# A change to a kernel

A Trainium2 kernel in raw Bass. Each change is traced through the code before it is run; then its result is given, and at the end why.

## The inputs

From the reference program:

~~~python
D_MODEL = 2048
BATCH = 1
SEQ = 256
DEPTH = 1
D_MIX = D_MODEL
D_ATTN = D_MIX // 2
D_SSM = D_MIX - D_ATTN
QK_HEAD_DIM = 64
V_HEAD_DIM = 2 * QK_HEAD_DIM
N_ATTN_HEADS = D_ATTN // V_HEAD_DIM
D_QK = 2 * N_ATTN_HEADS * QK_HEAD_DIM
SSM_GROUP = 16
N_SSM_GROUPS = D_SSM // SSM_GROUP
SSM_STATE = 64
D_IN = 2 * D_QK + D_ATTN + D_SSM
D_FF = ((8 * D_MODEL // 3) + 255) // 256 * 256
CONV_WIDTH = 3
N_BUCKETS = 32
MAX_DISTANCE = 128
Q_BLOCK = 128
EPS = 1e-6
DT_MIN = 1e-3
DT_MAX = 1e-1
kernel_name = "hymba_style_diffattn_s5_convffn_layer"
_drawn_inputs = setup_inputs
def setup_inputs(seed: int = 0) -> dict:
    key = jax.random.key(seed)
    ks = jax.random.split(key, 26)
    nrm = lambda k, shape, s: jax.random.normal(k, shape, jnp.float32) * s
    L, G, P, Hc = DEPTH, N_SSM_GROUPS, SSM_STATE, SSM_GROUP
    n_idx = jnp.arange(P, dtype=jnp.float32)
    return {
        "x": nrm(ks[0], (BATCH, SEQ, D_MODEL), 1.0),
        "ln_pre_mix": 1.0 + nrm(ks[1], (L, D_MODEL), 0.02),
        "ln_post_mix": 1.0 + nrm(ks[2], (L, D_MODEL), 0.02),
        "ln_pre_ffn": 1.0 + nrm(ks[3], (L, D_MODEL), 0.02),
        "ln_post_ffn": 1.0 + nrm(ks[4], (L, D_MODEL), 0.02),
        "w_in": nrm(ks[5], (L, D_MODEL, D_IN), D_MODEL ** -0.5),
        "lam_q1": nrm(ks[6], (L, QK_HEAD_DIM), 0.1),
        "lam_k1": nrm(ks[7], (L, QK_HEAD_DIM), 0.1),
        "lam_q2": nrm(ks[8], (L, QK_HEAD_DIM), 0.1),
        "lam_k2": nrm(ks[9], (L, QK_HEAD_DIM), 0.1),
        "attn_sub_norm": 1.0 + nrm(ks[10], (L, V_HEAD_DIM), 0.02),
        "rel_bias": nrm(ks[11], (N_BUCKETS, N_ATTN_HEADS), 0.5),
        "ssm_a_re": -0.5 + nrm(ks[12], (L, G, P), 0.01),
        "ssm_a_im": math.pi * n_idx + nrm(ks[13], (L, G, P), 0.01),
        "ssm_log_dt": jax.random.uniform(ks[14], (L, G), jnp.float32,
                                         math.log(DT_MIN), math.log(DT_MAX)),
        "ssm_b_re": nrm(ks[15], (L, G, P, Hc), (2 * Hc) ** -0.5),
        "ssm_b_im": nrm(ks[16], (L, G, P, Hc), (2 * Hc) ** -0.5),
        "ssm_c_re": nrm(ks[17], (L, G, Hc, P), (2 * P) ** -0.5),
        "ssm_c_im": nrm(ks[18], (L, G, Hc, P), (2 * P) ** -0.5),
        "ssm_d": nrm(ks[19], (L, G, Hc), 1.0),
        "ssm_w_glu": nrm(ks[20], (L, D_SSM, 2 * D_SSM), D_SSM ** -0.5),
        "w_out": nrm(ks[21], (L, D_MIX, D_MODEL), D_MIX ** -0.5),
        "w_up": nrm(ks[22], (L, D_MODEL, 2 * D_FF), D_MODEL ** -0.5),
        "conv_w": nrm(ks[23], (L, CONV_WIDTH, 1, 2 * D_FF), CONV_WIDTH ** -0.5),
        "conv_b": nrm(ks[24], (L, 2 * D_FF), 0.02),
        "w_down": nrm(ks[25], (L, D_FF, D_MODEL), D_FF ** -0.5),
    }
def setup_inputs(seed=0):
    import zlib
    import numpy as np
    out = dict(_drawn_inputs(seed))
    spreads = {}
    factors = {'ln_post_mix': 3.376,
     'ln_pre_ffn': 3.549,
     'ln_post_ffn': 17.308,
     'lam_q1': 2.789,
     'lam_k2': 8.0,
     'attn_sub_norm': 3.286,
     'ssm_a_re': 64.0,
     'ssm_a_im': 24.144,
     'ssm_log_dt': 24.936,
     'ssm_b_re': 34.256,
     'ssm_b_im': 33.832,
     'ssm_c_re': 34.432,
     'ssm_c_im': 33.848,
     'conv_b': 3.431}
    for name, (base, spread) in spreads.items():
        noise = np.random.default_rng([zlib.crc32(name.encode()), seed]).standard_normal(out[name].shape)
        drawn = base * np.exp(spread * noise) if base else spread * noise
        out[name] = __import__('jax').numpy.asarray(drawn.astype(out[name].dtype))
    for name, factor in factors.items():
        out[name] = (out[name] * factor).astype(out[name].dtype)
    return out
~~~

## The kernel

This version passes the check below. Parts that the changes do not touch are left out, as marked.

~~~python
import math
from contextlib import ExitStack
import concourse.bass as bass
from concourse import mybir
F32 = mybir.dt.float32
F32R = mybir.dt.float32r
ALU = mybir.AluOpType
ACT = mybir.ActivationFunctionType
AX = mybir.AxisListType
P = 128
D = 2048
T = 256
TT = T // P
KT = D // P
# ... lines 15 to 18 left out
NT = G // 2
PAIRS = NT // 2
M = T // 2
UT = D_SSM // P
DFF = 5632
CH = 512
CK = 4
CHUNK = CK * CH
UNITS_FFN = DFF // CH
# ... lines 28 to 30 left out
BAND = T + P
LAMBDA_INIT = 0.8 - 0.6 * math.exp(-0.3 * 0)
NEG = -1e30
# ... lines 34 to 39 stand in the diff
MAGIC16 = 1.5 * 2 ** 7
INV2PI = 1.0 / (2 * math.pi)
PI_A = 6.28125
# ... lines 43 to 48 left out
        self.sem, self.n = sem, 0
    def add(self, ins):
        ins.then_inc(self.sem, 1)
        self.n += 1
        return self.n
def build(nc, x, ln_pre_mix, ln_post_mix, ln_pre_ffn, ln_post_ffn, w_in, lam_q1, lam_k1, lam_q2, lam_k2,
# ... lines 55 to 57 left out
    with ExitStack() as ctx:
        def sb(name, shape, dt=F32):
            return ctx.enter_context(nc.sbuf_tensor(name, shape, dt))
        def sem(name):
            return ctx.enter_context(nc.semaphore(name))
        raw = sb("raw", [P, RING, CHUNK])
        w_hi = sb("w_hi", [P, RING, CHUNK], F32R)
# ... lines 65 to 77 stand in the diff
        sq4 = sb("sq4", [P, 4])
        heads_stat = sb("heads_stat", [P, 3, HEADS * TT])
        sm = sb("sm", [P, 2, 5, 2, 2])
        ssmp = sb("ssmp", [P, 24, NT])
        lamt = sb("lamt", [1, 4, DH])
        lamj = sb("lamj", [1, DH])
        lams = sb("lams", [1, 6])
        lam_col = sb("lam_col", [P, 1])
        gain_o = sb("gain_o", [P, 1])
        ps = ctx.enter_context(nc.psum_tensor("ps", [P, 8, 512], F32))
        def area(a, n):
            return arena[:, a:a + n]
        x_nat = area(0, 4096).rearrange("p (t d) -> p t d", t=TT)
# ... lines 91 to 96 left out
        CS = [area(10240 + 1024 * a, 1024).rearrange("p (i e h) -> p i e h", i=NT, e=2) for a in (0, 1)]
        band = area(8192, 3072).rearrange("p (h c) -> p h c", h=HEADS)
        onehot = arena[0:NB + 1, 8192:8192 + BAND]
        bandrow = arena[0:HEADS, 8576:8576 + BAND]
        relb = arena[0:NB + 1, 8960:8960 + HEADS]
        b_diag = [area(4096 + 1024 * a, 1024).rearrange("p (i e h) -> p i e h", i=NT, e=2) for a in (0, 1)]
        c_nat = [area(6144 + 1024 * a, 1024).rearrange("p (j e q) -> p j e q", j=UT, e=2) for a in (0, 1)]
        TMP = 12288
        junk = area(TMP, 2048)
        b_nat = [area(TMP + 2048 + 512 * a, 512).rearrange("p (i h) -> p i h", i=NT) for a in (0, 1)]
        b_prod = [area(TMP + 3072 + 512 * a, 512).rearrange("p (i h) -> p i h", i=NT) for a in (0, 1)]
# ... lines 108 to 114 stand in the diff
        cs_prod = [area(3072, 1024), area(TMP + 3072, 1024)]
        BT2 = [res[:, 1024 * a:1024 * a + 1024].rearrange("p (j q) -> p j q", j=UT) for a in (0, 1)]
        CS2 = [res[:, 2048 + 1024 * a:3072 + 1024 * a].rearrange("p (i c) -> p i c", i=NT) for a in (0, 1)]
        tab = [area(TMP + 4 * M * a, 4 * M).rearrange("p (f x) -> p f x", f=2) for a in (0, 1)]
        ph_a = area(TMP + 1024, 2 * M)
        ph_k = area(TMP + 1280, 2 * M)
        ph_f = [area(TMP + 1536 + 2 * M * a, 2 * M) for a in (0, 1)]
        rot_c = area(TMP + 2048, 4 * M).rearrange("p (a x) -> p a x", a=2)
        rot_s = area(TMP + 2560, 4 * M).rearrange("p (a x) -> p a x", a=2)
# ... lines 124 to 129 stand in the diff
        attT = [area(TMP + 2304 + 384 * a, 384) for a in (0, 1)]
        gate = area(TMP + 3072, 1024).rearrange("p (m t) -> p m t", t=T)
        junk_h = area(TMP + 4096, P)
        heads_out = area(0, 2048).rearrange("p (a c) -> p a c", c=P)
        xn2 = area(0, 4096).rearrange("p (t d) -> p t d", t=TT)
        gain_ffn = area(4096, D)
        hT = area(0, FT * T).rearrange("p (k t) -> p k t", k=FT)
        ca = [area(11264 + 1024 * a, 1024).rearrange("p (m t) -> p m t", m=4) for a in (0, 1)]
        gain = area(13312, D)
        big = area(15360, D)
# ... lines 140 to 143 left out
        split_used = sem("split_used")
        pool_lo = sem("pool_lo")
        x_in = [sem("x_in0"), sem("x_in1")]
# ... lines 147 to 153 stand in the diff
        pool_op = sem("pool_op")
        rows_ready = sem("rows_ready")
        sq_done, std_done, rstd_done = sem("sq_done"), sem("std_done"), sem("rstd_done")
        xn_ready = sem("xn_ready")
        turn_done = sem("turn_done")
        xh_ready = sem("xh_ready")
        xs_ready = sem("xs_ready")
# ... lines 161 to 170 left out
        phase_ready = sem("phase_ready")
        tab_abs, tab_ready = sem("tab_abs"), sem("tab_ready")
        bu_done = sem("bu_done")
# ... lines 174 to 181 stand in the diff
        sc_done, sc_read = sem("sc_done"), sem("sc_read")
        sm_op = sem("sm_op")
        neg_ready, exp_done = sem("neg_ready"), sem("exp_done")
# ... lines 185 to 202 left out
        def chunk_source(c):
            if c < C_QK:
                return win_d[:, CK * (c % 4):CK * (c % 4) + CK, 3072 + CH * (c // 4):3072 + CH * (c // 4) + CH]
            if c < C_V:
                u = (c - C_QK) // 4
                return win_d[:, CK * (c % 4):CK * (c % 4) + CK, CH * u:CH * u + CH]
            if c < C_GLU:
                half, quarter = V_ORDER[c - C_V]
                return win_d[:, CK * quarter:CK * quarter + CK, 2048 + CH * half:2048 + CH * half + CH]
            if c < C_OUT:
                u, half = divmod(c - C_GLU, 2)
                return wglu_d[:, CK * half:CK * half + CK, CH * u:CH * u + CH]
            return wout_d[OUT_ORDER[c - C_OUT]]
        def nth(n, t):
# ... lines 217 to 226 stand in the diff
            return ps[:, 2 * (unit % 2) + m // 2, T * (m % 2):T * (m % 2) + T]
        def acc_all(unit):
            return ps[:, 2 * (unit % 2):2 * (unit % 2) + 2, :].rearrange("p b (m t) -> p (b m) t", t=T)
# ... lines 230 to 235 left out
        def split_after(p):
            first = lambda n: C_QK + 3 + (0 if n == 0 else 1 + SSM_STEP * (n - 1) // 4)
            return range(first(p), min(first(p + 1), C_V + 6))
        RE_IM = (("re", "im", ALU.subtract), ("im", "re", ALU.add))
# ... lines 240 to 242 left out
        def _(sp):
            def load(dst, src, s):
                sp.dma_start(dst, src).then_inc(s, 16)
            def chunk(c):
                if c >= RING:
# ... lines 248 to 254 stand in the diff
            load(rows[0:32, :], ssm_a_re[0].rearrange("(i e) p -> i (e p)", e=2), rows_in)
            load(rows[32:64, :], ssm_a_im[0].rearrange("(i e) p -> i (e p)", e=2), rows_in)
            load(ldt2[64:96, :], ssm_log_dt[0].rearrange("(i e) -> i e", e=2), rows_in)
            chunk(1)
            load(rows2[0:8, :], ssm_d[0].rearrange("(k g) h -> k (g h)", k=UT), rows2_in)
            load(rows2[8:9, :], attn_sub_norm[0:1, :], rows2_in)
            load(rows_conv[0:2 * FT, 0:3, :], conv_w[0].rearrange("w o (k p) -> k (w o) p", p=P), conv_in)
            load(rows_conv[0:2 * FT, 3, :], conv_b[0].rearrange("(k p) -> k p", p=P), conv_in)
            load(arena[0:NB, 8960:8960 + HEADS], rel_bias, rel_in)
            load(onehot, bucket_onehot, rel_in)
            chunk(2)
            for n, lv in enumerate((lam_q1, lam_k1, lam_q2, lam_k2)):
                load(lamt[0:1, n, :], lv[0:1, :], lam_in)
            chunk(3)
            for a, cw in enumerate((ssm_c_re, ssm_c_im)):
# ... lines 270 to 276 stand in the diff
                chunk(c)
                if c == C_GLU + 4:
                    sp.wait_ge(y_out, UT)
                    for t in range(TT):
                        load(x1[:, t, :], x_d[t], res_in)
                if c == C_OUT + 6:
                    sp.wait_ge(ho_in, 4)
                    load(gain, ln_post_mix[0:1, :].to_broadcast([P, D]), gain1_in)
                    load(gain_ffn, ln_pre_ffn[0:1, :].to_broadcast([P, D]), gain_ffn_in)
            with sp.Fori(0, UNITS_FFN) as i:
                for j in range(8):
                    sp.wait_ge(lo_ready, i * 8 + (C_UP + j - RING + 1))
                    src = wup_d[:, CK * (j % 4):CK * (j % 4) + CK, bass.ds(i * CH + DFF * (j // 4), CH)]
                    sp.dma_start(grid(raw, j % RING), src).then_inc(raw_in[j % RING], 16)
            sp.wait_ge(out_gained, 2 * TT)
            sp.dma_start(gain, ln_post_ffn[0:1, :].to_broadcast([P, D])).then_inc(gain2_in, 16)
            with sp.Fori(0, FT // RING) as i:
                for j in range(RING):
                    sp.wait_ge(lo_ready, i * RING + (C_DOWN + j - RING + 1))
                    sp.dma_start(raw[:, j:j + 1, :], wdown_d[:, bass.ds(i * RING + j, 1), :])\
                        .then_inc(raw_in[j], 16)
            sp.wait_ge(out_sum, 6)
            load(out_d[0], x1[:, 0, :], out_done)
            for q in range(4):
                sp.wait_ge(out_sum, 7 + q)
                load(out_d[1][:, CH * q:CH * q + CH], x1[:, 1, CH * q:CH * q + CH], out_done)
            sp.wait_ge(out_done, 16 * 5)
        @block.gpsimd
        def _(pool):
# ... lines 306 to 322 left out
            top = Tally(pool_op)
            def step(ins):
                pool.wait_ge(pool_op, top.add(ins))
# ... lines 326 to 338 left out
            def phases(p):
                def times(dst, name):
                    step(nc.gpsimd.tensor_tensor(dst.rearrange("p (e m) -> p e m", e=2),
                                                 steps[:, :].unsqueeze(1).to_broadcast([P, 2, M]),
                                                 par(name)[:, tile_of(p, 0):tile_of(p, 1) + 1:4].unsqueeze(2).to_broadcast([P, 2, M]),
                                                 ALU.mult))
                f = ph_f[p % 2]
                times(ph_a, "phi_h")
                times(ph_k, "phi")
                step(nc.gpsimd.tensor_scalar(ph_k, ph_k, MAGIC, MAGIC, ALU.add, ALU.subtract))
                step(nc.gpsimd.tensor_tensor(ph_a, ph_a, ph_k, ALU.subtract))
                times(ph_k, "phi_l")
                if p >= 2:
                    pool.wait_ge(tab_ready, p - 1)
                step(nc.gpsimd.tensor_tensor(f, ph_a, ph_k, ALU.add))
                nc.gpsimd.tensor_scalar(f, f, HALF_IN, -HALF_IN, ALU.min, ALU.max).then_inc(phase_ready, 1)
# ... lines 355 to 359 left out
            step(nc.gpsimd.tensor_tensor(CS2[0], flat(CS[0]), lam_of("lre"), ALU.mult))
            step(nc.gpsimd.tensor_tensor(prod, flat(CS[1]), lam_of("lim"), ALU.mult))
            nc.gpsimd.tensor_tensor(CS2[0], CS2[0], prod, ALU.add).then_inc(cs2_ready[0], 1)
            pool.wait_ge(bdiag_ready, 4)
            pool.wait_ge(prep_out, 14)
# ... lines 365 to 372 stand in the diff
                nc.gpsimd.tensor_tensor(w_lo[:, j, :], raw[:, j, :], w_hi[:, j, :].bitcast(F32), ALU.subtract)\
                    .then_inc(pool_lo, 1)
        @block.scalar
        def _(act):
            def norm(n, t, src, scratch):
                act.wait_ge(sq_done, nth(n, t) - 1)
                nc.scalar.activation(scratch, src, ACT.Square, accum_out=stat[:, n, 0, t:t + 1]).then_inc(sq_done, 1)
                act.wait_ge(sq_done, nth(n, t))
                nc.scalar.activation(stat[:, n, 1, t:t + 1], stat[:, n, 0, t:t + 1], ACT.Sqrt, bias=consts[:, 0:1],
                                     scale=1.0 / D).then_inc(std_done, 1)
            def norm_ps(n, t):
# ... lines 384 to 392 left out
                nc.scalar.activation(stat[:, n, 4, t:t + 1], stat[:, n, 0, t:t + 1], ACT.Identity,
                                     bias=consts[:, 0:1], scale=1.0 / D).then_inc(sq_done, 1)
                act.wait_ge(out_gained, 2 * m + 1)
                nc.scalar.activation(big[:, D // 2:D], halves[1], ACT.Square, accum_out=stat[:, n, 3, t:t + 1])\
                    .then_inc(half_sq, 1)
                act.wait_ge(sq_done, nth(n, t))
                act.wait_ge(half_sq, 2 * m + 2)
                nc.scalar.activation(stat[:, n, 1, t:t + 1], stat[:, n, 3, t:t + 1], ACT.Sqrt,
# ... lines 401 to 407 stand in the diff
                    act.wait_ge(split_used, c - RING + 1)
                nc.scalar.copy(w_hi[:, c % RING, :], raw[:, c % RING, :]).then_inc(hi_ready, 1)
            def prep(n):
                act.wait_ge(prep_done, n + 1)
# ... lines 412 to 431 stand in the diff
            act.wait_ge(par_v, 1)
            nc.scalar.activation(par("mag"), par("ad"), ACT.Exp).then_inc(par_a, 1)
            act.wait_ge(lam_v, 2)
# ... lines 435 to 437 left out
            nc.scalar.activation(par("cos"), par("ab"), ACT.Sin, bias=consts[:, 1:2], scale=-1.0).then_inc(par_a, 1)
            nc.scalar.copy(prm2[:, :], prep(1)[:, 0:UT + 1]).then_inc(prep_out, 1)
            nc.scalar.copy(conv[:, :, :], prep(2)[:, 0:8 * FT].rearrange("p (c k) -> p c k", c=4)).then_inc(prep_out, 1)
            nc.scalar.copy(bandrow, prep(3)[0:HEADS, 0:BAND]).then_inc(prep_out, 1)
# ... lines 442 to 453 left out
            def take_u(u):
                act.wait_ge(split_used, 4 * (u + 1))
                nc.scalar.copy(uT[:, 4 * u:4 * u + 4, :], acc_all(u)).then_inc(acc_out, 1)
            take_u(0)
            hi(8)
            nc.scalar.copy(lam_col[:, :], prep(8)[:, 0:1]).then_inc(prep_out, 1)
            act.wait_ge(band_out, 16)
            for n, dst in ((9, BT[0]), (11, BT[1]), (14, BT2[0]), (16, BT2[1])):
                for q in (0, 1):
                    nc.scalar.copy(dst[:, 4 * q:4 * q + 4, :],
                                   prep(n + q).rearrange("p (j q) -> p j q", j=4)).then_inc(prep_out, 1)
                if n == 11:
                    nc.scalar.copy(K0T, prep(13)[:, 0:256].rearrange("p (j h) -> p j h", j=UT)).then_inc(prep_out, 1)
                    hi(9)
            hi(10)
            take_u(1)
# ... lines 470 to 476 stand in the diff
                nc.scalar.activation(tab[p % 2][:, 0, :], tab[p % 2][:, 0, :], ACT.Sin, bias=consts[:, 1:2],
                                     scale=-2 * math.pi).then_inc(tab_ready, 1)
            def take_qk(u):
                act.wait_ge(split_used, C_QK + 4 * (u + 1))
                dst = (qT if u < 2 else kT)[:, 4 * (u % 2):4 * (u % 2) + 4, :]
                nc.scalar.copy(dst, acc_all(u)).then_inc(acc_out, 1)
            def take_v(half):
# ... lines 484 to 489 stand in the diff
                for c in split_after(p):
                    hi(c)
                    if (c - C_QK) % 4 == 3 and C_QK + 4 < c < C_V + 4:
# ... lines 493 to 502 stand in the diff
            act.dma_start(band[:, :, P:P + T], shifted(0, T)).then_inc(band_in, 16)
            nc.scalar.activation(uT, uT, ACT.Gelu_apprx_tanh).then_inc(gelu_done, 1)
            act.wait_ge(gelu_done, 1)
            act.wait_ge(split_used, C_V + 4)
            nc.scalar.copy(xs[:, UT:KT, 0, :], uT).then_inc(glu_hi, 1)
            hi(C_GLU + 1)
            take_v(0)
            def take_attT(h):
# ... lines 511 to 513 left out
                nc.scalar.copy(attT[h % 2], ps[:, 6, 0:384]).then_inc(attT_ready, 1)
# ... lines 515 to 533 left out
            for c in range(HEADS):
# ... lines 535 to 538 left out
                if c == HEADS - 1:
                    act.wait_ge(z_ready, 1)
                    act.wait_ge(split_used, C_GLU + HEADS - 1)
                    nc.scalar.copy(xs[:, UT:UT + 4, 0, :], zT[:, 0:4, :]).then_inc(z_hi, 1)
                if c % 2:
                    u = c // 2
                    act.wait_ge(split_used, C_GLU + c + 1)
                    if u < 2:
                        nc.scalar.copy(zT[:, 4 * u:4 * u + 4, :], acc_all(u)).then_inc(acc_out, 1)
# ... lines 548 to 553 left out
            nc.scalar.activation(heads_stat[:, 1, :], heads_stat[:, 0, :], ACT.Sqrt, bias=consts[:, 0:1],
                                 scale=1.0 / P).then_inc(hs_std, 1)
            hi(C_OUT + 3)
            act.wait_ge(z_ready, 2)
            nc.scalar.copy(xs[:, UT + 4:KT, 0, :], zT[:, 4:8, :]).then_inc(z_hi, 1)
            for b in range(4):
                act.wait_ge(ho_turned, b + 1)
                nc.scalar.activation(xs[:, 2 * b:2 * b + 2, 0, :], ps[:, 4 + b, :].rearrange("p (m t) -> p m t", t=T),
                                     ACT.Identity, scale=gain_o[:, 0:1]).then_inc(ho_hi, 1)
# ... lines 563 to 571 left out
            for b in range(4):
                take_hi(1, 0, b)
                act.wait_ge(out_sum, 2 + b)
                cols = slice(CH * b, CH * b + CH)
# ... lines 576 to 578 left out
            nc.scalar.activation(stat[:, 2, 1, 1:2], stat[:, 2, 0, 1:2], ACT.Sqrt, bias=consts[:, 0:1],
                                 scale=1.0 / D).then_inc(std_done, 1)
# ... lines 581 to 583 left out
            def hi_loop(j, s, loads):
                act.wait_ge(raw_in[j], loads)
                act.wait_ge(split_used, s)
                nc.scalar.copy(w_hi[:, j, :], raw[:, j, :]).then_inc(hi_ready, 1)
            def first_tap(i, a):
# ... lines 589 to 591 left out
                for m in range(4):
                    col = i * 4 + (m + FT * a)
                    last = nc.scalar.activation(ca[a][:, m, :], acc(a, m), ACT.Identity,
                                                scale=conv[:, 2, bass.ds(col, 1)], bias=conv[:, 3, bass.ds(col, 1)])
                    if m % 2:
                        last.then_inc(ca_ready, 1)
            def unit(i, last):
# ... lines 599 to 601 left out
                for j in range(RING):
                    hi_loop(j, i * 8 + (C_UP + RING + j + 1), i * 32 + 16 * (C_UP // RING + 3))
                    if last and j == 0:
                        nc.scalar.copy(xs[:, 0:RING, 0, :], hT[:, 0:RING, :]).then_inc(hs_hi, RING)
# ... lines 606 to 612 left out
            def hidden_hi(j, k):
                nc.scalar.copy(xs[:, j:j + 1, 0, :], hT[:, k, :]).then_inc(hs_hi, 1)
# ... lines 615 to 622 left out
        def _(dve):
            V = nc.vector
            def rstd(n, t):
                dve.wait_ge(std_done, nth(n, t))
# ... lines 627 to 659 stand in the diff
                if n:
                    dve.wait_ge(lam_v, 1)
                lv.add(V.tensor_tensor_reduce(out=lamj[:, :], in0=lamt[0:1, 2 * n, :], in1=lamt[0:1, 2 * n + 1, :],
                                              scale=1.0, scalar=0.0, op0=ALU.mult, op1=ALU.add,
# ... lines 664 to 734 left out
            V.tensor_tensor(CS2[1], flat(CS[1]), lam_of("lre"), ALU.mult).then_inc(cs2_step, 1)
            V.tensor_tensor(prod, flat(CS[0]), lam_of("lim"), ALU.mult).then_inc(cs2_step, 1)
            dve.wait_ge(cs2_step, 2)
            V.tensor_tensor(CS2[1], CS2[1], prod, ALU.subtract).then_inc(cs2_ready[1], 1)
# ... lines 739 to 745 stand in the diff
                    V.scalar_tensor_tensor(u, u, prm2[:, j:j + 1],
# ... lines 747 to 759 stand in the diff
                dve.wait_ge(bu_used, p + 1)
                top.add(V.tensor_tensor(scan_in[:, 0, :], rot_c[:, 0, :], rot_s[:, 1, :], ALU.add))
                top.add(V.tensor_tensor(scan_in[:, 1, :], rot_c[:, 1, :], rot_s[:, 0, :], ALU.subtract))
                dve.wait_ge(tile_op, top.n)
                for a in (0, 1):
                    for e in (0, 1):
                        tile = slice(M * e, M * e + M)
                        i = tile_of(p, e)
                        decay = par("decay")[:, i:i + 1].to_broadcast([P, M])
# ... lines 769 to 788 stand in the diff
            lo(C_V + 7)
            lo(C_GLU)
            dve.wait_ge(glu_hi, 1)
            V.tensor_tensor(xs[:, UT:KT, 1, :], uT, xs[:, UT:KT, 0, :].bitcast(F32), ALU.subtract).then_inc(glu_in, 1)
            so = Tally(sm_op)
            TILES = ((0, slice(0, P)), (1, slice(P, P + T)))
# ... lines 795 to 826 left out
            def gated_lo(u):
                dve.wait_ge(z_hi, u + 1)
                V.tensor_tensor(xs[:, UT + 4 * u:UT + 4 * u + 4, 1, :], zT[:, 4 * u:4 * u + 4, :],
                                xs[:, UT + 4 * u:UT + 4 * u + 4, 0, :].bitcast(F32), ALU.subtract).then_inc(z_in, 1)
# ... lines 831 to 850 left out
            for b in range(4):
                dve.wait_ge(ho_hi, b + 1)
                V.scalar_tensor_tensor(xs[:, 2 * b:2 * b + 2, 1, :], ps[:, 4 + b, :].rearrange("p (m t) -> p m t", t=T),
                                       gain_o[:, 0:1], xs[:, 2 * b:2 * b + 2, 0, :].bitcast(F32),
                                       ALU.mult, ALU.subtract).then_inc(ho_in, 1)
# ... lines 856 to 874 left out
            def pre_ffn(t, b):
                cols = slice(CH * b, CH * b + CH)
                V.scalar_tensor_tensor(xn2[:, t, cols], x1[:, t, cols], stat[:, 2, 2, t:t + 1], gain_ffn[:, cols],
                                       ALU.mult, ALU.mult).then_inc(xn_ready, 1)
# ... lines 879 to 897 left out
            V.tensor_reduce(stat[:, 2, 0, 1:2], sq4[:, :], AX.X, ALU.add).then_inc(sq4_sum, 1)
# ... lines 899 to 934 left out
            def unit(i, last):
# ... lines 936 to 938 left out
                for j in range(RING):
                    lo_loop(j, i * 8 + (C_UP + 2 * RING + j + 1))
                    if last and j == 0:
                        dve.wait_ge(hs_hi, RING)
                        V.tensor_tensor(xs[:, 0:RING, 1, :], hT[:, 0:RING, :], xs[:, 0:RING, 0, :].bitcast(F32),
                                        ALU.subtract).then_inc(hs_ready, RING)
# ... lines 945 to 958 left out
            add_out(3, 0, slice(0, D))
            gain_out(3, 1)
            rstd(3, 1)
            for q in range(4):
                add_out(3, 1, slice(CH * q, CH * q + CH))
        @block.tensor
        def _(pe):
            mm = nc.tensor.matmul
            def turn(n, t, src):
# ... lines 968 to 974 stand in the diff
                hi_w, lo_w = grid(w_hi, j), grid(w_lo, j)
                for kk in kks:
                    start, stop = first and kk == 0, last_chunk and kk == CK - 1
                    x_hi, x_lo = xs[:, act_k0 + k0 + kk, 0, :], xs[:, act_k0 + k0 + kk, 1, :]
                    for m in range(4):
                        w = slice(P * m, P * m + P)
                        dst = acc(unit, m)
                        mm(dst, hi_w[:, kk, w], x_hi, start=start and m % 2 == 0, stop=False, skip_group_check=True)
                        mm(dst, hi_w[:, kk, w], x_lo, start=False, stop=False, skip_group_check=True)
# ... lines 984 to 995 left out
            def v_step(n, kk):
                half, quarter = V_ORDER[n]
                j = (C_V + n) % RING
                hi_w, lo_w = grid(w_hi, j)[:, kk, :], grid(w_lo, j)[:, kk, :]
                k = CK * quarter + kk
                start, stop = quarter == 2 and kk == 0, quarter == 1 and kk == CK - 1
                for t in range(TT):
                    x_hi, x_lo = xs[:, k, 0, P * t:P * t + P], xs[:, k, 1, P * t:P * t + P]
                    dst = ps[:, 2 * half + t, :]
                    mm(dst, x_hi, hi_w, start=start, stop=False, skip_group_check=True)
                    mm(dst, x_hi, lo_w, start=False, stop=False, skip_group_check=True)
                    last = mm(dst, x_lo, hi_w, start=False, stop=stop, skip_group_check=True)
# ... lines 1008 to 1031 stand in the diff
            pe.wait_ge(conv_in, 32)
            for n in range(4):
                last = nc.tensor.transpose(ps[:, 6, 2 * FT * n:2 * FT * n + 2 * FT], rows_conv[0:2 * FT, n, :],
                                           ident[0:2 * FT, 0:2 * FT])
# ... lines 1036 to 1038 left out
            mm(ps[0:HEADS, 7, 0:BAND], relb, onehot, start=True, stop=True).then_inc(prep_done, 1)
# ... lines 1040 to 1051 left out
            mm(ps[:, 4, 0:1], ones[:, :], lams[:, 5:6], start=True, stop=True).then_inc(prep_done, 1)
# ... lines 1053 to 1079 left out
            def b_u(p):
                if p >= 2:
                    pe.wait_ge(bu_used, p - 1)
                for e in (0, 1):
                    rows_i, j = state_rows(tile_of(p, e))
                    u = uT[rows_i, j, :].rearrange("p (m o) -> p o m", o=2)
                    for a in (0, 1):
                        dst = ps[:, 4 + p % 2, 2 * M * a + M * e:2 * M * a + M * e + M]
                        mm(dst, BT2[a][rows_i, j, :], u[:, 0, :], start=e == 0 and a == 0, stop=False,
                           skip_group_check=True)
                        last = mm(dst, BT[a][rows_i, j, :], u[:, 1, :], start=False, stop=True, skip_group_check=True)
                last.then_inc(bu_done, 1)
            def c_x(p):
                group, q = divmod(p, 4)
# ... lines 1094 to 1112 stand in the diff
                pe.wait_ge(lo_ready, c + 1)
                if c < C_V:
                    unit, quarter = divmod(c - C_QK, 4)
                    if quarter == 0:
                        pe.wait_ge(acc_out, unit + 1)
# ... lines 1118 to 1132 stand in the diff
                        last = v_step(c - C_V, kk)
                last.then_inc(split_used, 1)
            for c in range(C_QK, C_V + 6):
                qkv_chunk(c, CK * (c - C_QK))
            def scores(h):
                if h == 0:
                    pe.wait_ge(acc_out, 6)
                    pe.wait_ge(bu_used, PAIRS)
# ... lines 1141 to 1154 left out
            def att_v(h):
# ... lines 1156 to 1158 left out
                cols = slice(P * h, P * h + P)
# ... lines 1160 to 1169 left out
            for c in range(HEADS):
# ... lines 1171 to 1176 left out
                pe.wait_ge(lo_ready, C_GLU + c + 1)
                channels_chunk((C_GLU + c) % RING, unit, CK * half, half == 0, half == 1, UT).then_inc(split_used, 1)
# ... lines 1179 to 1210 left out
            for q in range(4):
                pe.wait_ge(xs_ready, turned(1, 1, q))
# ... lines 1213 to 1282 left out
~~~

## The check

Each version is built for the chip and then run in the instruction-level simulator with its race detector on. The run must end, and the outputs must be finite and agree with the reference within bounds. A version can fail by a data race, a semaphore race, a deadlock, NaN or inf, wrong values, a read of memory that it has not written, or a refusal by the build. The simulator fills memory that was never written with NaN and refuses most reads of bytes that still belong to an earlier tile. The race detector takes semaphore waits and drains, with what follows from them, as order. Queue order serves between TensorE's matmuls and transposes, except in the row-tile case below; on another engine it does not order a compute instruction's write after an earlier compute instruction's read, whatever the distance. It also counts as data races, when nothing orders them, two engines on one PSUM bank and 32-partition quadrant, reads included; two matmuls from different row tiles of one tiling mode into one bank and quadrant; and two Pool instructions in which different Q7 cores both read or both write the same 16 partitions, the cores being counted from each operand's start partition. A wait on an engine's compute instruction covers its earlier compute instructions. Most reads of SBUF or PSUM bytes last written under another tensor's name are refused, padding included.

## Change 1, to the kernel above

~~~diff
--- before.py
+++ after.py
@@ -34,6 +34,7 @@
 C_QK, C_V, C_GLU, C_OUT, C_UP, C_DOWN = 8, 24, 32, 40, 56, 144
 RING = 4
 SSM_STEP = 5
+LAST_C_X = 83
 V_ORDER = ((0, 2), (0, 3), (1, 2), (1, 3), (0, 0), (0, 1), (1, 0), (1, 1))
 OUT_ORDER = tuple(range(UT, KT)) + tuple(range(UT))
 MAGIC = 1.5 * 2 ** 23
@@ -65,13 +66,15 @@
         w_lo = sb("w_lo", [P, RING, CHUNK], F32R)
         xs = sb("xs", [P, KT, 2, T], F32R)
         res = sb("res", [P, TT * D])
-        arena = sb("arena", [P, 17408])
+        arena = sb("arena", [P, 17920])
         ident = sb("ident", [P, P])
         steps = sb("steps", [P, M])
         consts = sb("consts", [P, 2])
         ones = sb("ones", [1, P])
         warm = sb("warm", [P, 1])
         prm = sb("prm", [P, 3 * NT])
+        gain_mix = sb("gain_mix", [P, KT])
+        gain_rows = sb("gain_rows", [KT, P])
         prm2 = sb("prm2", [P, UT + 1])
         conv = sb("conv", [P, 4, 2 * FT])
         stat = sb("stat", [P, 4, 5, TT])
@@ -108,7 +111,6 @@
         rows = area(TMP + 4096, P)
         rows2 = area(TMP + 4224, P)
         ldt2 = area(TMP + 4352, 2)
-        gain0_row = arena[0:1, TMP + 2048:TMP + 2048 + D]
         rows_conv = area(TMP + 4360, 4 * P).rearrange("p (c n) -> p c n", c=4)
         b_diag2 = [area(1024 * a, 1024).rearrange("p (i e h) -> p i e h", i=NT, e=2) for a in (0, 1)]
         b_prod2 = [area(2048 + 512 * a, 512).rearrange("p (i h) -> p i h", i=NT) for a in (0, 1)]
@@ -124,6 +126,9 @@
         scan_in = area(TMP + 3072, 4 * M).rearrange("p (a x) -> p a x", a=2)
         state = [area(TMP + 3584 + 4 * (M + 2) * a, 4 * (M + 2)).rearrange("p (a e m) -> p a e m", a=2, e=2)
                  for a in (0, 1)]
+        out_c = [area(a, 4 * M).rearrange("p (a x) -> p a x", a=2) for a in (17408, 5632)]
+        out_s = [area(a, 4 * M).rearrange("p (a x) -> p a x", a=2) for a in (4608, 5120)]
+        y_nat = area(4096, 512)
         K0T = area(TMP + 4624, 256).rearrange("p (j h) -> p j h", j=UT)
         sc = [area(TMP + 768 * a, 768).rearrange("p (s c) -> p s c", s=2) for a in (0, 1)]
         att = [area(TMP + 1536 + 384 * a, 384) for a in (0, 1)]
@@ -147,7 +152,7 @@
         rows_in, rows2_in, conv_in, rel_in = sem("rows_in"), sem("rows2_in"), sem("conv_in"), sem("rel_in")
         lam_in, b_in, c_in = sem("lam_in"), sem("b_in"), sem("c_in")
         band_out, band_in = sem("band_out"), sem("band_in")
-        gain0_in, gain0_ready = sem("gain0_in"), sem("gain0_ready")
+        gain0_in, gain0_turned, gain0_ready = sem("gain0_in"), sem("gain0_turned"), sem("gain0_ready")
         res_in, gain1_in, gain_ffn_in, gain2_in = sem("res_in"), sem("gain1_in"), sem("gain_ffn_in"), sem("gain2_in")
         out_done = sem("out_done")
         pool_ready = sem("pool_ready")
@@ -174,8 +179,10 @@
         bu_used = sem("bu_used")
         tile_op = sem("tile_op")
         zero_ready = sem("zero_ready")
+        turned_back = sem("turned_back")
         state_ready = sem("state_ready")
         y_done = sem("y_done")
+        y_copied, y_turned = sem("y_copied"), sem("y_turned")
         y_out = sem("y_out")
         gelu_done = sem("gelu_done")
         glu_hi, glu_in = sem("glu_hi"), sem("glu_in")
@@ -217,10 +224,12 @@
             return ((0, 0), (0, 1), (1, 0), (2, 0), (1, 1), (2, 1), (3, 0), (3, 1)).index((n, t)) + 1
         def turned(n, t, b):
             return 8 * n + 4 * t + b + 1
+        def taken(n, t, b):
+            return 2 * b + t + 1 if n == 0 else turned(n, t, b)
         def group(hi_or_lo, t, b):
             return xs[:, 4 * b:4 * b + 4, hi_or_lo, P * t:P * t + P]
-        def turned_ps(t, b):
-            return ps[:, 4 * t + b, :].rearrange("p (k c) -> p k c", c=P)
+        def turned_ps(n, t, b):
+            return ps[:, 2 * b + t if n == 0 else 4 * t + b, :].rearrange("p (k c) -> p k c", c=P)
         def grid(ring, j):
             return ring[:, j, :].rearrange("p (k n) -> p k n", k=CK)
         def acc(unit, m):
@@ -248,7 +257,7 @@
                     sp.wait_ge(lo_ready, c - RING + 1)
                 dst = grid(raw, c % RING) if c < C_OUT else raw[:, c % RING, :]
                 load(dst, chunk_source(c), raw_in[c % RING])
-            load(gain0_row, ln_pre_mix[0:1, :], gain0_in)
+            load(gain_rows[:, :], ln_pre_mix[0].rearrange("(k p) -> k p", p=P), gain0_in)
             for t in range(TT):
                 load(x_nat[:, t, :], x_d[t], x_in[t])
             chunk(0)
@@ -270,7 +279,6 @@
                 for e in (0, 1):
                     load(c_nat[a][:, :, e, :], cw[0].rearrange("g h p -> (g h) p").rearrange("(j r) p -> r j p", r=P),
                          c_in)
-            sp.wait_ge(gain0_ready, 1)
             for a, bw in enumerate((ssm_b_re, ssm_b_im)):
                 load(b_nat[a], bw[0].rearrange("g p h -> (g p) h").rearrange("(i q) h -> q i h", q=P), b_in)
             for c in range(RING, C_UP):
@@ -365,8 +373,18 @@
             pool.wait_ge(cs2_ready[1], 1)
             for a in (0, 1):
                 nc.gpsimd.memset(area(TMP + 3584 + 4 * (M + 2) * a, 4 * (M + 2)), 0.0).then_inc(zero_ready, 1)
-            for p in range(1, PAIRS):
-                phases(p)
+            phases(1)
+            for p in range(PAIRS):
+                if p + 2 < PAIRS:
+                    phases(p + 2)
+                pool.wait_ge(turned_back, 2 * p + 2)
+                if p >= 2:
+                    pool.wait_ge(y_done, p - 1)
+                for a, op in ((0, ALU.subtract), (1, ALU.add)):
+                    nc.gpsimd.tensor_tensor(state[p % 2][:, a, :, 1:M + 1],
+                                            out_c[p % 2][:, a, :].rearrange("p (e m) -> p e m", e=2),
+                                            out_s[p % 2][:, 1 - a, :].rearrange("p (e m) -> p e m", e=2), op)\
+                        .then_inc(state_ready, 1)
             for s in (C_UP + 2, C_UP + 3):
                 j = s % RING
                 pool.wait_ge(hi_ready, s + 1)
@@ -401,7 +419,14 @@
                                      bias=stat[:, n, 4, t:t + 1], scale=1.0 / D).then_inc(std_done, 1)
             def take_hi(n, t, b):
                 act.wait_ge(turn_done, turned(n, t, b))
-                nc.scalar.copy(group(0, t, b), turned_ps(t, b)).then_inc(xh_ready, 1)
+                if n == 0:
+                    for kk in range(4):
+                        k = 4 * b + kk
+                        last = nc.scalar.activation(xs[:, k, 0, P * t:P * t + P], turned_ps(0, t, b)[:, kk, :],
+                                                    ACT.Identity, scale=gain_mix[:, k:k + 1])
+                else:
+                    last = nc.scalar.copy(group(0, t, b), turned_ps(1, t, b))
+                last.then_inc(xh_ready, 1)
             def hi(c):
                 act.wait_ge(raw_in[c % RING], 16 * (c // RING + 1))
                 if c >= RING:
@@ -412,20 +437,20 @@
                 return ps[:, 4 + n % 4, :]
             act.wait_ge(pool_ready, 4)
             nc.scalar.activation(warm[:, :], consts[:, 0:1], ACT.Sqrt).then_inc(par_a, 1)
+            act.wait_ge(gain0_turned, 1)
+            nc.scalar.copy(gain_mix[:, :], ps[:, 7, 0:KT]).then_inc(gain0_ready, 1)
             for t in range(TT):
                 act.wait_ge(x_in[t], 16)
                 norm(0, t, x_nat[:, t, :], junk)
-            for b in range(4):
-                take_hi(0, 0, b)
+            act.wait_ge(gain0_ready, 1)
+            take_hi(0, 0, 0)
             hi(0)
             take_hi(0, 1, 0)
-            take_hi(0, 1, 1)
+            for b in range(1, 4):
+                take_hi(0, 0, b)
+                take_hi(0, 1, b)
+                hi(b)
             nc.scalar.copy(prm[:, :], prep(0)[:, 0:3 * NT]).then_inc(prep_out, 1)
-            hi(1)
-            take_hi(0, 1, 2)
-            hi(2)
-            take_hi(0, 1, 3)
-            hi(3)
             act.wait_ge(prep_out, 1)
             nc.scalar.activation(par("dt"), log_dt, ACT.Exp).then_inc(par_a, 1)
             hi(4)
@@ -470,7 +495,7 @@
             def table(p):
                 act.wait_ge(phase_ready, p + 1)
                 if p >= 2:
-                    act.wait_ge(state_ready, 2 * p - 2)
+                    act.wait_ge(turned_back, 2 * p - 2)
                 nc.scalar.activation(tab[p % 2][:, 0, :], ph_f[p % 2], ACT.Abs).then_inc(tab_abs, 1)
                 nc.scalar.activation(tab[p % 2][:, 1, :], ph_f[p % 2], ACT.Sin, scale=2 * math.pi)
                 act.wait_ge(tab_abs, p + 1)
@@ -484,6 +509,11 @@
                 act.wait_ge(split_used, C_V + 6 + 2 * half)
                 nc.scalar.copy(v[:, :, CH * half:CH * half + CH], ps[:, 2 * half:2 * half + 2, :])\
                     .then_inc(acc_out, 1)
+            def copy_y(g):
+                act.wait_ge(y_done, 4 * g + 4)
+                if g >= 1:
+                    act.wait_ge(y_turned, g)
+                nc.scalar.copy(y_nat, ps[:, 6 + g % 2, :]).then_inc(y_copied, 1)
             table(0)
             table(1)
             for p in range(PAIRS):
@@ -493,10 +523,14 @@
                         if c == C_QK + 7:
                             act.wait_ge(cs2_ready[0], 1)
                         take_qk((c - C_QK) // 4 - 1)
+                if p % 4 == 1 and p > 1:
+                    copy_y(p // 4 - 1)
                 if p + 2 < PAIRS:
                     table(p + 2)
-            for c in range(C_V + 6, C_GLU + 1):
-                hi(c)
+            hi(C_V + 6)
+            copy_y(PAIRS // 4 - 1)
+            hi(C_V + 7)
+            hi(C_GLU)
             act.wait_ge(y_out, UT)
             shifted = lambda m, n: bass.AP(band_dram.tensor, P - 1 + m, [[BAND - 1, P], [P * BAND, HEADS], [1, n]])
             act.dma_start(band[:, :, 0:P], shifted(P, P)).then_inc(band_in, 16)
@@ -627,33 +661,38 @@
                 V.reciprocal(stat[:, n, 2, t:t + 1], stat[:, n, 1, t:t + 1]).then_inc(rstd_done, 1)
                 dve.wait_ge(rstd_done, nth(n, t))
             def take_lo(n, t, b):
-                dve.wait_ge(xh_ready, turned(n, t, b))
-                V.tensor_tensor(group(1, t, b), turned_ps(t, b), group(0, t, b).bitcast(F32), ALU.subtract)\
-                    .then_inc(xs_ready, 1)
+                dve.wait_ge(xh_ready, taken(n, t, b))
+                if n == 0:
+                    for kk in range(4):
+                        k = 4 * b + kk
+                        cols = slice(P * t, P * t + P)
+                        last = V.scalar_tensor_tensor(xs[:, k, 1, cols], turned_ps(0, t, b)[:, kk, :],
+                                                      gain_mix[:, k:k + 1], xs[:, k, 0, cols].bitcast(F32),
+                                                      ALU.mult, ALU.subtract)
+                else:
+                    last = V.tensor_tensor(group(1, t, b), turned_ps(1, t, b), group(0, t, b).bitcast(F32),
+                                           ALU.subtract)
+                last.then_inc(xs_ready, 1)
             def lo(c):
                 j = c % RING
                 dve.wait_ge(hi_ready, c + 1)
                 V.tensor_tensor(w_lo[:, j, :], raw[:, j, :], w_hi[:, j, :].bitcast(F32), ALU.subtract)\
                     .then_inc(lo_ready, 1)
-            gain_mix = ps[:, 4:8, :].rearrange("p b n -> p (b n)")
             for t in range(TT):
                 rstd(0, t)
-                dve.wait_ge(gain0_ready, 1)
-                V.scalar_tensor_tensor(x_nat[:, t, :], x_nat[:, t, :], stat[:, 0, 2, t:t + 1], gain_mix,
-                                       ALU.mult, ALU.mult).then_inc(xn_ready, 1)
+                V.tensor_scalar(x_nat[:, t, :], x_nat[:, t, :], stat[:, 0, 2, t:t + 1], None, ALU.mult)\
+                    .then_inc(xn_ready, 1)
+            dve.wait_ge(gain0_ready, 1)
+            take_lo(0, 0, 0)
+            lo(0)
+            take_lo(0, 1, 0)
             dve.wait_ge(rows_in, 16 * 3)
             V.tensor_copy(rows[64:96, :].rearrange("p (e q) -> p e q", e=2),
                           ldt2[64:96, :].unsqueeze(2).to_broadcast([32, 2, PS])).then_inc(rows_ready, 1)
-            for b in range(4):
+            for b in range(1, 4):
                 take_lo(0, 0, b)
-            lo(0)
-            take_lo(0, 1, 0)
-            take_lo(0, 1, 1)
-            lo(1)
-            take_lo(0, 1, 2)
-            lo(2)
-            take_lo(0, 1, 3)
-            lo(3)
+                take_lo(0, 1, b)
+                lo(b)
             lv = Tally(lam_v)
             dve.wait_ge(lam_in, 16 * 4)
             for n in (0, 1):
@@ -739,7 +778,7 @@
             for c in range(C_QK, C_QK + 3):
                 lo(c)
             def add_skip(g):
-                dve.wait_ge(y_done, 4 * g + 4)
+                dve.wait_ge(y_turned, g + 1)
                 for e in (0, 1):
                     j = 2 * g + e
                     u = uT[:, j, :].rearrange("p (m o) -> p o m", o=2)
@@ -747,13 +786,14 @@
                                            ps[:, 6 + g % 2, T * e:T * e + T].rearrange("p (o m) -> p o m", o=2),
                                            ALU.mult, ALU.add).then_inc(y_out, 1)
             top = Tally(tile_op)
-            dve.wait_ge(zero_ready, 2)
             for p in range(PAIRS):
                 bu = ps[:, 4 + p % 2, :].rearrange("p (a x) -> p a x", a=2)
                 cos2 = tab[p % 2][:, 0:1, :].to_broadcast([P, 2, 2 * M])
                 sin2 = tab[p % 2][:, 1:2, :].to_broadcast([P, 2, 2 * M])
                 dve.wait_ge(tab_ready, p + 1)
                 dve.wait_ge(bu_done, p + 1)
+                if p >= 1:
+                    dve.wait_ge(turned_back, 2 * p)
                 top.add(V.tensor_tensor(rot_c, bu, cos2, ALU.mult))
                 V.tensor_tensor(rot_s, bu, sin2, ALU.mult).then_inc(bu_used, 1)
                 dve.wait_ge(tile_op, top.n)
@@ -769,20 +809,13 @@
                         top.add(V.tensor_tensor_scan(rot_c[:, a, tile], decay, scan_in[:, a, tile], 0.0,
                                                      ALU.mult, ALU.add))
                 dve.wait_ge(tile_op, top.n)
-                top.add(V.tensor_tensor(scan_in, rot_c, cos2, ALU.mult))
-                top.add(V.tensor_tensor(rot_s, rot_c, sin2, ALU.mult))
-                dve.wait_ge(tile_op, top.n)
                 if p >= 2:
-                    dve.wait_ge(y_done, p - 1)
-                for a, op in ((0, ALU.subtract), (1, ALU.add)):
-                    V.tensor_tensor(state[p % 2][:, a, :, 1:M + 1],
-                                    scan_in[:, a, :].rearrange("p (e m) -> p e m", e=2),
-                                    rot_s[:, 1 - a, :].rearrange("p (e m) -> p e m", e=2), op)\
-                        .then_inc(state_ready, 1)
-                dve.wait_ge(state_ready, 2 * p + 2)
+                    dve.wait_ge(state_ready, 2 * p - 2)
+                V.tensor_tensor(out_c[p % 2], rot_c, cos2, ALU.mult).then_inc(turned_back, 1)
+                V.tensor_tensor(out_s[p % 2], rot_c, sin2, ALU.mult).then_inc(turned_back, 1)
                 for c in split_after(p):
                     lo(c)
-                if p % 4 == 1 and p > 1:
+                if p % 4 == 2 and p > 2:
                     add_skip(p // 4 - 1)
             lo(C_V + 6)
             add_skip(PAIRS // 4 - 1)
@@ -968,7 +1001,7 @@
                 for b in range(4):
                     pe.wait_ge(xn_ready, t + 1 if n == 0 else TT + 4 * t + b + 1)
                     for kk in range(4):
-                        last = nc.tensor.transpose(ps[:, 4 * t + b, P * kk:P * kk + P],
+                        last = nc.tensor.transpose(turned_ps(n, t, b)[:, kk, :],
                                                    src[:, t, P * (4 * b + kk):P * (4 * b + kk) + P], ident[:, :])
                     last.then_inc(turn_done, 1)
             def channels_chunk(j, unit, k0, first, last_chunk, act_k0, kks=range(CK)):
@@ -1008,24 +1041,23 @@
                 return last
             pe.wait_ge(pool_ready, 5)
             pe.wait_ge(gain0_in, 16)
-            for n in range(4):
-                last = mm(ps[:, 4 + n, :], ones[:, :], gain0_row[:, CH * n:CH * n + CH], start=True, stop=True)
-            last.then_inc(gain0_ready, 1)
+            nc.tensor.transpose(ps[:, 7, 0:KT], gain_rows[:, :], ident[0:KT, 0:KT]).then_inc(gain0_turned, 1)
+            pe.wait_ge(gain0_ready, 1)
             for t in range(TT):
                 turn(0, t, x_nat)
             def u_chunk(c):
-                pe.wait_ge(xs_ready, turned(0, 1, min(c, 3)))
+                pe.wait_ge(xs_ready, taken(0, 1, min(c, 3)))
                 pe.wait_ge(lo_ready, c + 1)
                 channels_chunk(c % RING, c // 4, CK * (c % 4), c % 4 == 0, c % 4 == 3, 0).then_inc(split_used, 1)
+            u_chunk(0)
+            u_chunk(1)
             pe.wait_ge(rows_in, 16 * 3)
             pe.wait_ge(rows_ready, 1)
-            pe.wait_ge(xs_ready, turned(0, 1, 0))
+            pe.wait_ge(xs_ready, taken(0, 0, 2))
             nc.tensor.transpose(ps[:, 4, 0:3 * NT], rows[0:3 * NT, :], ident[0:3 * NT, 0:3 * NT])\
                 .then_inc(prep_done, 1)
-            u_chunk(0)
-            u_chunk(1)
             u_chunk(2)
-            pe.wait_ge(xs_ready, turned(0, 1, 3))
+            pe.wait_ge(xs_ready, taken(0, 1, 3))
             pe.wait_ge(rows2_in, 32)
             nc.tensor.transpose(ps[:, 5, 0:UT + 1], rows2[0:UT + 1, :], ident[0:UT + 1, 0:UT + 1])\
                 .then_inc(prep_done, 1)
@@ -1094,19 +1126,26 @@
                 pe.wait_ge(state_ready, 2 * p + 2)
                 if q == 0 and group >= 2:
                     pe.wait_ge(y_out, 2 * group - 2)
+                y = ps[:, 6 + group % 2, :].rearrange("p (o e c) -> p o e c", o=2, e=2)
                 for e in (0, 1):
                     i = tile_of(p, e)
                     rows_i, j = state_rows(i)
-                    y = ps[rows_i, 6 + group % 2, T * e:T * e + T]
+                    even, odd = (y[:, o, e, 32 * q:32 * q + 32] for o in (0, 1))
+                    for a in (0, 1):
+                        mm(even, state[p % 2][:, a, e, 0:M], CS2[a][:, i, :], start=q == e == a == 0, stop=False,
+                           skip_group_check=True)
+                        mm(odd, state[p % 2][:, a, e, 1:M + 1], CS[a][:, i, :, :].rearrange("p e h -> p (e h)"),
+                           start=False, stop=a == 1, skip_group_check=True)
                     u = uT[rows_i, j, :].rearrange("p (m o) -> p o m", o=2)
-                    mm(y[:, 0:M], K0T[rows_i, j, :], u[:, 0, :], start=e == 0, stop=False, skip_group_check=True)
-                    for a in (0, 1):
-                        mm(y[:, 0:M], CS2[a][:, i, :], state[p % 2][:, a, e, 0:M], start=False, stop=a == 1,
-                           skip_group_check=True)
-                    for a in (0, 1):
-                        last = mm(y[:, M:T], CS[a][:, i, :, :].rearrange("p e h -> p (e h)"),
-                                  state[p % 2][:, a, e, 1:M + 1], start=False, stop=a == 1, skip_group_check=True)
+                    last = mm(even, u[:, 0, :], K0T[rows_i, j, :], start=False, stop=True, skip_group_check=True)
                 last.then_inc(y_done, 1)
+            def turn_y(g):
+                pe.wait_ge(y_copied, g + 1)
+                for o in (0, 1):
+                    for e in (0, 1):
+                        last = nc.tensor.transpose(ps[:, 6 + g % 2, T * e + M * o:T * e + M * o + M],
+                                                   y_nat[:, T * o + M * e:T * o + M * e + M], ident[:, :])
+                last.then_inc(y_turned, 1)
             pe.wait_ge(acc_out, 2)
             pe.wait_ge(prep_out, 18)
             def qkv_chunk(c, s0):
@@ -1118,15 +1157,21 @@
                 elif c - C_V in (0, 2):
                     pe.wait_ge(acc_out, 5 + (c - C_V) // 2)
                 for kk in range(CK):
-                    p = (s0 + kk) // SSM_STEP
-                    if (s0 + kk) % SSM_STEP == 0 and p < PAIRS + 2:
-                        if p < PAIRS:
-                            b_u(p)
+                    p, off_beat = divmod(s0 + kk, SSM_STEP)
+                    if not off_beat and p < PAIRS:
+                        b_u(p)
+                    if not off_beat and 2 <= p <= PAIRS:
                         if p == 2:
                             pe.wait_ge(cs2_ready[0], 1)
                             pe.wait_ge(cs2_ready[1], 1)
-                        if p >= 2:
-                            c_x(p - 2)
+                            pe.wait_ge(zero_ready, 2)
+                        c_x(p - 2)
+                    if s0 + kk == LAST_C_X:
+                        c_x(PAIRS - 1)
+                    if not off_beat and p % 4 == 2 and 2 < p < PAIRS:
+                        turn_y(p // 4 - 1)
+                    if s0 + kk == LAST_C_X + 4:
+                        turn_y(PAIRS // 4 - 1)
                     if c < C_V:
                         last = channels_chunk(c % RING, unit, CK * quarter, quarter == 0, quarter == 3, 0, (kk,))
                     else:
~~~

### Trace

1. Hunks in order.
- New `LAST_C_X = 83`. Arena grows 17408→17920 words; `gain_mix` and `gain_rows` are added, `gain0_row` goes.
- `out_c`, `out_s`, `y_nat` are new arena views. Semaphores `gain0_turned`, `turned_back`, `y_copied`, `y_turned` are new.
- `taken`, and `turned_ps(n,t,b)` with bank 2b+t for n=0.
- SP loads `gain_rows` and loses its `gain0_ready` wait before `b_nat`.
- Pool takes over the `state` writes, interleaved with `phases`.
- ACT: gain applied in `take_hi`, new order, `table` waits `turned_back`, `copy_y`.
- DVE: gain applied in `take_lo`, plain normalisation, `out_c`/`out_s` products, `add_skip` waits `y_turned`.
- PE: gain transpose, `u_chunk` order, `c_x` with operands swapped, `turn_y`, new slots.

2. Space, in bytes per partition. `raw`, `w_hi`, `w_lo`, `xs` take 131072 and `res` 16384, giving 147456. The arena's 71680 gives 219136. `ident` and `steps` 1024, `consts` 8, `ones` 512, `warm` 4, `prm` 384, `gain_mix` 64, `gain_rows` 512, `prm2` 36, `conv` 1408, `stat` 160, `sq4` 16, `heads_stat` 192, `sm` 160, `ssmp` 3072, `lamt` 1024, `lamj` 256, `lams` and the two columns 32: 228000. Rounding small tensors up to 32 adds about 160. The active size is 229376. The old total, 225376, already exceeded the 208 KiB left after DMA scratch, so that carve-out is not what limits this build. It fits.

3. Gain. `gain_rows` [16,128] arrives by `gain0_in`; PE transposes it into bank 7, columns 0:16. ACT waits `gain0_turned` 1, copies, increments `gain0_ready`. PE waits that before `turn(0,...)` overwrites bank 7 at t=1, b=3. ACT and DVE both wait `gain0_ready` before using `gain_mix`. Column k holds gains 128k+p, which is what partition p of transposed block k needs. Correct and ordered.

4. Does the removed SP wait expose `b_nat`? It covers 14336..15360; `junk` ends at 14336, and the old user `gain0_row` is gone. No earlier access printed.

5. First-norm banks. Pairs (b,t) use bank 2b+t. Both ACT and DVE run (0,b0), (1,b0), (0,b1), (1,b1)..., so the count is 2b+t+1, matching `taken`. `turn_done` stays 4t+b+1 in PE order. `u_chunk(0)` writes banks 0,1 after `xs_ready` 2, which covers both. `u_chunk(1)` needs k 4..7, `xs_ready` 4. Prep 0 writes bank 4 after `taken(0,0,2)`=5, exactly the value that frees it; prep 1 writes bank 5 after 8. `u_chunk(1)` needs `lo(1)`, issued after b=1 takes. No cycle.

6. DVE WAR and RAW. `rot_c` at p≥1 waits `turned_back` 2p, covering both products of p-1. `out_c[p%2]` waits `state_ready` 2p-2, Pool's iteration p-2 complete. Products follow a `tile_op` wait on the scans. `table(p)` overwrites `tab[p%2]` after `turned_back` 2p-2, iteration p-2. All closed.

7. Pool. Iteration p waits `turned_back` 2p+2 (RAW) and `y_done` p-1, meaning `c_x(p-2)` finished with that state buffer. Column 0 comes from memset; PE waits `zero_ready` 2 before `c_x(0)`. The memset and later state writes have waited `step` instructions between them. `phases(p+2)` waits `tab_ready` p+1: before iteration 0's state only table 0 is needed, and `table(0)` needs only phase 0.

8. Are the new arena views live elsewhere? `out_s`, `y_nat`, `out_c[1]` lie in 4096..6144, over `b_diag`. DVE's first write follows `bu_done` 1, behind PE's earlier transposes and its `prep_out` 18 wait. `out_c[0]` is the new arena tail. The definitions of q, k and v are left out; v is written by ACT only after `y_out` UT, which follows every read of the new views. The `cs2_ready` guard on `take_qk` stands. No collision follows from printed lines.

9. Slots and deadlock. In the loop over `range(C_QK, C_V + 6)`, slots run 0..87. `c_x(3)` is at slot 25; ACT's p=5 does `hi(17)` (needs `split_used` 14, chunk 13, slots 20-23), then `copy_y(0)` with `y_done` 4. `turn_y(0)` is at slot 30, where `b_u(6)` precedes it; DVE `add_skip(0)` comes in iteration 6. `c_x(8)` at slot 50 waits `y_out` 2, available. Middle-late: `take_qk(3)` and `copy_y(2)` at p=13 need chunk 23 and slot 65; `turn_y(2)` is slot 70 in chunk 25, whose `lo` came in iteration 12. Last: `c_x(14)` slot 80, `c_x(15)` slot 83, `turn_y(3)` slot 87 in chunk 29, with `lo(29)` in iteration 15 and `copy_y(3)` after `hi(30)`, which needs `split_used` 27. No cycle.

10. Values of `c_x`. `state` [128,128] stationary, `CS2` [128,32] moving: output is [time,32 channels] at o·256+e·128+32q. The only start is q=e=a=0, clearing bits over all quadrants; every later first write finds bits clear and overwrites. `turn_y` moves `y_nat` at T·o+M·e to T·e+M·o, the layout `add_skip` reads with `(o m)`. Odd lacks K0 as before. Right.

11. Bank sharing. `copy_y` reads bank 6+g%2 after the group's last matmul; the next group uses the other bank; `turn_y` waits `y_copied`; `y_nat` reuse waits `y_turned`; group g+2 waits `y_out`. Closed.

12. Row tiles: the K0 product has K=32 on `rows_i`, now writing all four quadrants. For q and q+1 the row tiles differ and share the bank. Is anything between them? No semaphore orders `c_x(p)` before `c_x(p+1)`; Pool's wait reaches only p-1. But four or more K=128 matmuls of another tiling mode, into the same bank, lie between in queue order, and the rule names two row tiles of one mode. Queue order serves for each neighbouring pair, full against partial, and so carries across. Within one `c_x` both e use the same rows. The Trainium skill, in its PSUM page, describes the collision for simultaneous access, which these separators keep apart. It remains the least certain point.

13. Weighing: every new buffer has its wait, counts agree, and banks are freed before reuse. The riskiest access is the K0 matmul across row tiles, closed by the full-array matmuls between. The forecast is a pass, with a data race the main alternative.

Verdict before the run: it passes the check (chance of passing: 66 in 100).

### Result

The version failed with a data race.

~~~text
PsumBankConflict: PSUM bank conflict (core 0): PE WRITE(ps) and the earlier PE WRITE(ps) both use PSUM bank 6, partitions 0-31, and nothing orders them: the earlier instruction is PE instruction #691 and engine PE is only synchronized with PE instructions through #613. PSUM collision: two Tensor Engine matmuls from different row tiles (stationary operands at SBUF partitions 0 and 32, tiling mode 32x128) write the same PSUM bank quadrant (partitions 0-127 and 0-127) without ordering. The PE array runs different row tiles of one tiling mode concurrently; on trn2 this is NRT error 1004 (PSUM_COLLISION) at 4 or more fp32 columns per matmul and silently wrong sums at 1-2 columns.
Prior Instruction I-3442 :  PE Matmult out=[dt.float32@ps_set+3200:[[4096, 128], [1, 32]]] in=[dt.float32@arena_set+16944:[[17920, 32], [1, 32]], dt.float32@arena_set+6400:[[17920, 32], [2, 128]]] start_tensor_calc=False stop_tensor_calc=True tile_size=(32, 128) tile_position=(0, 0)  update:S[y_done]++1
Current Instruction I-3518 :  PE Matmult out=[dt.float32@ps_set+3104:[[4096, 128], [1, 32]]] in=[dt.float32@arena_set+590352:[[17920, 32], [1, 32]], dt.float32@arena_set+579584:[[17920, 32], [2, 128]]] start_tensor_calc=False stop_tensor_calc=True tile_size=(32, 128) tile_position=(32, 0) 
~~~

## Trying a fix

The message names two TensorE writes to bank 6 in tiling mode 32x128. The prior one, at ps+3200, is the K0 product of `c_x(0)` with e=1: 3072+128, row tile 0. The current one, at ps+3104, is that of `c_x(1)` with e=0: 3072+32, row tile 32. The change replaced `ps[rows_i, ...]` by `ps[:, ...]`, so this `K0T[rows_i, j, :]` product now writes all four quadrants from a row tile that moves with q. Step 12 took the full-array matmuls between as order, but queue order does not carry across row tiles of one tiling mode in one bank and quadrant. The repair can supply completion of the previous `c_x`. `y_done` already counts it, so `c_x(p)` with q above 0 waits for p. At q = 0 the `y_out` wait covers the bank's previous group, where there is one.

~~~diff
--- before.py
+++ after.py
@@ -1127,4 +1127,6 @@
                 if q == 0 and group >= 2:
                     pe.wait_ge(y_out, 2 * group - 2)
+                if q:
+                    pe.wait_ge(y_done, p)
                 y = ps[:, 6 + group % 2, :].rearrange("p (o e c) -> p o e c", o=2, e=2)
                 for e in (0, 1):
~~~

The increment with value p comes from the last matmul of `c_x(p - 1)`, already queued on the same engine, so the wait cannot deadlock and covers that call's K0 products. Later increments are ordered after the wait. Both values of e share one row tile, and `b_u` reuses a bank only after `bu_used`. No space or count changes. The remaining risk is a second fault, in the new arena views or the slot order, that the race hid. Chance of passing: 85 in 100.

The patched version passed the check.

The run confirms that a wait on `y_done` for p removes the race, and it shows no second fault; the patched version was not run on a chip. The patch cures the fault and keeps the whole change. The wait stands before the K=128 matmuls too, though only the `K0T` product needs it. That both values of `e` share one row tile rests on `tile_of` and `state_rows`, whose definitions are left out; the passing run agrees with it. No other printed place needs mending.

## Why change 1 failed

The deciding rule is in the check and the message: queue order does not serve across row tiles of one tiling mode that write the same bank and quadrant, and between those only waits and drains, with what follows from them, count as order. The K=128 matmuls in between are neither. The Trainium skill's PSUM page leaves it to software to keep such writes apart.

Before the change, `y = ps[rows_i, ...]` put each K0 product in the quadrant of its own rows.

Whether these two could overlap on a chip, with full-array matmuls issued between and matmuls completing in program order, is not run and not settled.

The trace in hindsight. Step 12 went wrong. It found the right pair, then closed it with "Queue order serves for each neighbouring pair, full against partial, and so carries across." That transitivity was assumed. No printed PE wait before `c_x(p)` reaches `c_x(p-1)` of the same group: `state_ready` reaches only `c_x(p-2)`, through Pool's `y_done` wait.

The printed code shows the care needed: `b_u` also writes 128 partitions from K=32 row tiles, and reuses its bank only after `pe.wait_ge(bu_used, p - 1)`.

Step 13 repeats the false closure as its ground for a pass. Step 9's finding of no cycle holds, since the patched version, with one more wait, ran to its end.

To carry over. When a change lets matmuls from different row tiles of one tiling mode write the same bank and quadrant, as swapping the operands of K=32 products did here, look for a semaphore wait or a drain between the row tiles; full-array matmuls in between do not count as order in this check.
